# A change to a kernel

A Trainium2 kernel in Tile for eight cores. Each change is traced through the code before it is run; then its result is given, and at the end why.

## The inputs

From the reference program:

~~~python
D_MODEL = 1024
BATCH = 1
SEQ = 1024
DEPTH = 2
GRID_W = 64
CTX_LEN = 256
HEAD_DIM = 64
N_HEADS_TOTAL = D_MODEL // HEAD_DIM
A_HEADS = N_HEADS_TOTAL // 2
A_KV_HEADS = A_HEADS // 4
A_REP = A_HEADS // A_KV_HEADS
B_HEADS = N_HEADS_TOTAL // 4
C_HEADS = N_HEADS_TOTAL // 4
DIFF_DIM = HEAD_DIM // 2
WIN_H_MAX = 8
WIN_W = 16
Q_BLOCK = 128
FFN_DIM = ((8 * D_MODEL // 3 + 127) // 128) * 128
ROPE_THETA = 10000.0
EPS = 1e-6
IN_SIZES = (A_HEADS * HEAD_DIM, A_KV_HEADS * HEAD_DIM, A_KV_HEADS * HEAD_DIM,
            B_HEADS * HEAD_DIM, B_HEADS * HEAD_DIM, B_HEADS * HEAD_DIM,
            C_HEADS * HEAD_DIM, C_HEADS * HEAD_DIM, C_HEADS * HEAD_DIM)
IN_COLS = A_HEADS * HEAD_DIM + 2 * A_KV_HEADS * HEAD_DIM + 3 * B_HEADS * HEAD_DIM + 3 * C_HEADS * HEAD_DIM
kernel_name = "hybrid_gqa_natten_diffattn_convffn_prefix"
_drawn_inputs = setup_float32
def setup_float32(seed: int = 0) -> dict:
    key = jax.random.key(0)
    ks = jax.random.split(key, 26)
    D = D_MODEL
    def nrm(k, shape, s):
        return jax.random.normal(k, shape, jnp.float32) * s
    return {
        "x": nrm(ks[0], (BATCH, SEQ, D), 1.0),
        "c": nrm(ks[1], (BATCH, D), 1.0),
        "ctx": nrm(ks[2], (BATCH, CTX_LEN, D), 1.0),
        "c_ctx": nrm(ks[3], (D,), 1.0),
        "w_ada": nrm(ks[4], (DEPTH, D, 6 * D), 0.5 * D ** -0.5),
        "b_ada": nrm(ks[5], (DEPTH, 6 * D), 0.01),
        "g_norm1": 1.0 + nrm(ks[6], (DEPTH, D), 0.01),
        "w_in": nrm(ks[7], (DEPTH, D, IN_COLS), D ** -0.5),
        "gq_a": 1.0 + nrm(ks[8], (DEPTH, HEAD_DIM), 0.01),
        "gk_a": 1.0 + nrm(ks[9], (DEPTH, HEAD_DIM), 0.01),
        "gq_b": 1.0 + nrm(ks[10], (DEPTH, HEAD_DIM), 0.01),
        "gk_b": 1.0 + nrm(ks[11], (DEPTH, HEAD_DIM), 0.01),
        "rpb_b": nrm(ks[12], (DEPTH, B_HEADS, 2 * WIN_H_MAX - 1, 2 * WIN_W - 1), 0.02),
        "gq_c": 1.0 + nrm(ks[13], (DEPTH, DIFF_DIM), 0.01),
        "gk_c": 1.0 + nrm(ks[14], (DEPTH, DIFF_DIM), 0.01),
        "lambda_q1": nrm(ks[15], (DEPTH, DIFF_DIM), 0.1),
        "lambda_k1": nrm(ks[16], (DEPTH, DIFF_DIM), 0.1),
        "lambda_q2": nrm(ks[17], (DEPTH, DIFF_DIM), 0.1),
        "lambda_k2": nrm(ks[18], (DEPTH, DIFF_DIM), 0.1),
        "g_subln": 1.0 + nrm(ks[19], (DEPTH, 2 * DIFF_DIM), 0.01),
        "w_out": nrm(ks[20], (DEPTH, D, D), D ** -0.5),
        "g_norm2": 1.0 + nrm(ks[21], (DEPTH, D), 0.01),
        "w_up": nrm(ks[22], (DEPTH, D, 2 * FFN_DIM), D ** -0.5),
        "conv_w": nrm(ks[23], (DEPTH, 3, 2 * FFN_DIM), 3 ** -0.5),
        "conv_b": nrm(ks[24], (DEPTH, 2 * FFN_DIM), 0.01),
        "w_down": nrm(ks[25], (DEPTH, FFN_DIM, D), FFN_DIM ** -0.5),
    }
def setup_float32(seed=0):
    import zlib
    import numpy as np
    out = dict(_drawn_inputs(seed))
    spreads = {}
    factors = {'b_ada': 3.761,
     'g_norm1': 8.0,
     'gq_a': 8.0,
     'gk_a': 8.0,
     'gq_b': 8.0,
     'gk_b': 8.0,
     'rpb_b': 30.382,
     'gq_c': 8.0,
     'gk_c': 8.0,
     'lambda_q1': 8.0,
     'lambda_k1': 8.0,
     'lambda_q2': 8.0,
     'lambda_k2': 8.0,
     'g_subln': 42.158,
     'g_norm2': 8.0,
     'conv_b': 8.0}
    for name, (base, spread) in spreads.items():
        noise = np.random.default_rng([zlib.crc32(name.encode()), seed]).standard_normal(out[name].shape)
        drawn = base * np.exp(spread * noise) if base else spread * noise
        out[name] = __import__('jax').numpy.asarray(drawn.astype(out[name].dtype))
    for name, factor in factors.items():
        out[name] = (out[name] * factor).astype(out[name].dtype)
    return out
def setup_inputs():
    return {k: jnp.asarray(v).astype(jnp.bfloat16) for k, v in setup_float32(0).items()}
~~~

## The kernel

This version passes the check below. Parts that the changes do not touch are left out, as marked.

~~~python
import math
import numpy as np
import concourse.bass as bass
from concourse import mybir
BF = mybir.dt.bfloat16
F16 = mybir.dt.float16
F32 = mybir.dt.float32
ACTF = mybir.ActivationFunctionType
ALU = mybir.AluOpType
AX = mybir.AxisListType
ET = mybir.EngineType
GRP = [list(range(8))]
ALL = ("core_a", "core_b", "hbm")
EPS = 1e-6
P = 128
NT = 160
FFT = 22
# ... lines 18 to 43 left out
def _mask_table():
    m = np.full((8, 128, 640), -1e30, np.float32)
    for p in range(8):
        r0 = 2 * _win_start(p)
        for q in range(128):
            r, c = 2 * p + q // 64, q % 64
            rs = min(max(r - 4, 0), 8)
            cs = min(max(c - 8, 0), 48)
            for kr in range(rs, rs + 8):
                j = kr - r0
                assert 0 <= j < 10
                m[p, q, j * 64 + cs:j * 64 + cs + 16] = 0.0
# ... lines 56 to 59 left out
def kernel(tc, ins, outs):
    nc = tc.nc
    V, S, G, T = nc.vector, nc.scalar, nc.gpsimd, nc.tensor
# ... lines 63 to 81 left out
    with ExitStack() as es:
        cp = es.enter_context(tc.sbuf_pool(name="cst", bufs=1))
        ar = es.enter_context(tc.sbuf_pool(name="ar", bufs=1))
        wk = es.enter_context(tc.sbuf_pool(name="wk", bufs=1))
        pp = es.enter_context(tc.psum_pool(name="ps", bufs=1))
        dr = es.enter_context(tc.tile_pool(name="dr", bufs=1, space=bass.MemoryType.DRAM))
        def pt(name="pt"):
            return pp.tile([P, 512], F32, name=name, tag="t", bufs=6)
        def po(name="po"):
            return pp.tile([P, 512], F32, name=name, tag="o", bufs=2)
        def aft(a, b):
            tc.add_manual_dep(a.ins, b.ins.name, mybir.DependencyInfo(mybir.DependencyClass.Sync, mybir.DependencyReason.DATA), reason="load order")
        def mm(out, lhsT, rhs, start=True, stop=True):
            return T.matmul(out, lhsT=lhsT, rhs=rhs, start=start, stop=stop)
        def order(a, b):
            tc.add_manual_dep(a.ins, b.ins.name, mybir.DependencyInfo(mybir.DependencyClass.NoSync, mybir.DependencyReason.DATA), reason="table order")
# ... lines 98 to 101 left out
        rowA = cp.tile([28, 128], BF, name="rowA")
        rowB = cp.tile([44, 128], BF, name="rowB")
        cbft = cp.tile([P, 384], BF, name="cbft")
        c16t = cp.tile([P, 1280], F16, name="c16t")
        nc.sync.dma_start(out=rowA[0:8], in_=ins["c"][0, :].rearrange("(k f) -> k f", f=128))
        nc.scalar.dma_start(out=rowA[8:16], in_=ins["c_ctx"][:].rearrange("(k f) -> k f", f=128))
        nc.scalar.dma_start(out=rowA[16:28], in_=ins["b_ada"][:, :].rearrange("l (k f) -> (l k) f", f=128))
        nc.scalar.dma_start(out=cbft[:], in_=d_cbf[:, :])
        wada = [ar.tile([P, 8, 768], BF, name="wada0", offset=40960)]
        nc.sync.dma_start(out=wada[0][:], in_=ins["w_ada"][0].rearrange("(k p) n -> p k n", p=P))
        xin = ar.tile([P, 1024], BF, name="xin", offset=65536)
        nc.sync.dma_start(out=xin[:], in_=ins["x"][0])
        cin = ar.tile([32, 1024], BF, name="cin", offset=67584)
        nc.sync.dma_start(out=cin[:], in_=ins["ctx"][0])
        nc.scalar.dma_start(out=c16t[:], in_=d_c16[:, :])
        tload = S.preload_act_table_set(LNEXP)
        for nm, r, n in (("g_norm1", 0, 16), ("g_norm2", 16, 16)):
            nc.gpsimd.dma_start(out=rowB[r:r + n], in_=ins[nm][:, :].rearrange("l (k f) -> (l k) f", f=128))
        GR = {}
        r = 32
        for nm, d in (("gq_a", 64), ("gk_a", 64), ("gq_b", 64), ("gk_b", 64), ("gq_c", 32), ("gk_c", 32)):
            GR[nm] = r
# ... lines 124 to 135 stand in the diff
        win = {}
        pid = nc.sync.partition_id()
        rope = cp.tile([P, 4, NT], F32, name="rope")
        nc.sync.dma_start(out=rope[:], in_=d_rope[bass.ds(pid, 1)].rearrange("o p a t -> (o p) a t"))
        ident16 = c16t[:, 0:128]
        b64, b32 = c16t[:, 128:256], c16t[:, 256:384]
        identb, onesb, flipb = cbft[:, 0:128], cbft[:, 128:256], cbft[:, 256:384]
        def sel(i, b):
            o = 384 + i * 224 + b * 32
            return c16t[:, o:o + 96]
        ones32 = cp.tile([P, 128], F32, name="ones32")
        G.memset(ones32[:], 1.0)
        mp64 = [cp.tile([P, 4, 65], F16, name="mp64_%d" % i) for i in range(2)]
        mp96 = [cp.tile([P, 4, 97], F16, name="mp96_%d" % i) for i in range(2)]
        mpx64 = cp.tile([P, 3, 65], F16, name="mpx64")
        mpx96 = cp.tile([P, 2, 97], F16, name="mpx96")
        for t in mp64 + mp96 + [mpx64, mpx96]:
            G.memset(t[:], 0.0)
        kABm = cp.tile([P, 6, NT], F16, name="kABm")
        G.memset(kABm[64:128], 1.0)
        kCm = cp.tile([P, 8, NT], F16, name="kCm")
        G.memset(kCm[96:128], 1.0)
        vm = cp.tile([P, 10, 66], F16, name="vm")
        G.memset(vm[:], 1.0)
        vcm = cp.tile([32, 10, 66], F16, name="vcm")
        G.memset(vcm[:], 1.0)
        hal = cp.tile([P, 10, 8, 4], F16, name="hal")
        G.memset(hal[:], 0.0)
        QA = cp.tile([P, 8, NT], F16, name="QA")
        QB = cp.tile([P, 4, NT], F16, name="QB")
        QC = cp.tile([P, 8, NT], F16, name="QC")
# ... lines 167 to 171 left out
        tp = pp.tile([P, 1024], BF, name="tpv", tag="t", bufs=6)
# ... lines 173 to 175 left out
        for hf in range(2):
            tp = pp.tile([P, 4, 256], BF, name="tpx", tag="t", bufs=6)
# ... lines 178 to 185 left out
        V.tensor_scalar(se[:], se[:], 1.0, None, op0=ALU.add)
        V.reciprocal(se[:], se[:])
        V.tensor_tensor(sc0[:], vecA[:, 0:16], se[:], ALU.mult)
        mv = cp.tile([P, 8, 4], F16, name="mv")
# ... lines 190 to 193 left out
        def modulation(l):
            ps = pt("psm")
            for j in range(6):
                for k in range(8):
                    mm(ps[:, j * 4:j * 4 + 4], wada[l][:, k, j * 128:(j + 1) * 128], mv[:, k, :], k == 0, k == 7)
            pm = cp.tile([P, 6, 2], F32, name="pm%d" % l)
            psv = ps[:, 0:24].rearrange("p (j s) -> p j s", s=4)
            pa = cp.tile([P, 6, 2], F32, name="pa%d" % l)
            V.tensor_tensor(pa[:], psv[:, :, 0:2], vecA[:, 16 + 6 * l:22 + 6 * l].unsqueeze(2).to_broadcast([P, 6, 2]), ALU.add)
            V.tensor_tensor(pm[:], psv[:, :, 2:4], pa[:], ALU.add)
            return pm
        def mod_bcast(l, pm):
            mod = cp.tile([P, 8, 12], F32, name="mod%d" % l)
            with tc.collective(replica_groups=GRP, shared_outs=[mod[:]], sems=1) as cc:
                inc = cc.remote_dma_broadcast_einops(mod[:], pm[:].rearrange("p j s -> p (j s)"), remote_sem=cc.sems[0], repeat="R p f -> S p R f")
                cc.wait_inc(cc.sems[0], inc, acquire=[mod[:]])
                tr = cc.triggers[-1]
            mods.append(mod[:].rearrange("p r (j s) -> p (r j) s", s=2))
            return tr
        tr0 = mod_bcast(0, modulation(0))
        load_win(0, win, ("akv", "bkv", "ckv", "qa", "bq", "cq"), tr0)
        gq = {}
        gsc = cp.tile([P, 12], F32, name="gsc")
        tp = pp.tile([P, 1024], BF, name="tpw", tag="t", bufs=6)
        T.transpose(tp[:, 0:44], rowB[:], identb[0:44, 0:44])
        V.tensor_copy(vec[:], tp[:, 0:44])
        for j, (nm, sc) in enumerate((("gq_a", 0.125), ("gk_a", 1.0), ("gq_b", 0.125), ("gk_b", 1.0), ("gq_c", 32 ** -0.5), ("gk_c", 1.0))):
            V.tensor_scalar(gsc[:, 2 * j:2 * j + 2], vec[:, GR[nm]:GR[nm] + 2], sc, None, op0=ALU.mult)
            for l in range(2):
                gq[nm, l] = gsc[:, 2 * j + l:2 * j + l + 1]
        lrow = cp.tile([1, 384], BF, name="lrow")
        for j, nm in enumerate(("lambda_q1", "lambda_k1", "lambda_q2", "lambda_k2")):
            nc.gpsimd.dma_start(out=lrow[0:1, 0:256].rearrange("o (l j d) -> o l j d", l=2, d=32)[:, :, j, :], in_=ins[nm][:, :].unsqueeze(0))
        nc.gpsimd.dma_start(out=lrow[0:1, 256:384], in_=ins["g_subln"][:, :].rearrange("l d -> (l d)").unsqueeze(0))
# ... lines 228 to 239 left out
        R = dr.tile([4232], BF, name="R")
# ... lines 241 to 247 left out
        def load_raw(l):
            bt = wk.tile([P, 4, 10, 64], BF, name="braw%d" % l, tag="braw")
            for i in range(2):
                off = (r0s - pid) * 62 + (256 + l * 1860 + (7 - i) * 31 + 15 - 63)
# ... lines 252 to 267 left out
        ps = pt("psl")
# ... lines 269 to 286 left out
        def new_bias(l):
            biases.append(wk.tile([P, 4, 640], BF, name="bias%d" % l, tag="bias"))
        def build_bias(l, h):
            rawv = braw[l][:, h].rearrange("p j c -> p (j c)")
            dst = biases[l][:, h, :]
            for a, b in ((0, 512), (512, 640)):
                ps = pt("psb")
# ... lines 294 to 299 left out
        class Norm:
# ... lines 301 to 306 left out
            def scales(self):
                l, c0 = self.l, self.c0
# ... lines 309 to 311 left out
            def square(self, m0, n=1):
                S.activation(self.sq[:, m0:m0 + n, :self.W], xT[:, m0:m0 + n, :self.W], ACTF.Square)
            def summed(self, m):
                mm(self.ps[:, :self.W], onesb, self.sq[:, m, :self.W], m == 0, m == 7)
            def rstd(self):
                W = self.W
# ... lines 318 to 328 left out
            def apply(self, out, ox, oc, lo=None):
                W = self.W
# ... lines 331 to 362 left out
        nrm = None
        for l in range(2):
            last = l == 1
            W = 128 if last else NT
# ... lines 367 to 370 left out
            if nrm is None:
                nrm = Norm(0, 1, NT)
# ... lines 373 to 390 left out
            class Heads:
# ... lines 392 to 396 left out
                def proj(self, tiles, uselo=False):
                    Wn = self.Wn
                    for part in range(2 if uselo else 1):
                        hx = (h16, hlo)[part]
                        for j, (w, cs) in tiles:
                            for k in range(8):
                                mm(self.pv[:, j, :Wn], w[:, k, cs:cs + 128], hx[:, k, :Wn], self.first, j == self.n - 1 and k == 7 and part == uselo)
                                self.first = False
                def square(self):
                    n, Wn = self.n, self.Wn
                    self.sq = wk.tile([P, 3, NT], F16, name="sqh", tag="sqh", bufs=2)
                    S.activation(self.sq[:, 0:n, :Wn], self.pv[:, 0:n, :Wn], ACTF.Square, scale=1.0 / 16)
                def stat(self):
                    n, Wn = self.n, self.Wn
                    self.sv = pt("ss")[:, 0:480].rearrange("p (n t) -> p n t", t=NT)
                    mm(self.sv[:, 0:n, :Wn], self.blk, self.sq[:, 0:n, :Wn])
                    rs = self.rs = wk.tile([P, 3, NT], F32, name="rsh", tag="rsh", bufs=2)
                    S.activation(rs[:, 0:n, :Wn], self.sv[:, 0:n, :Wn], ACTF.Ln, bias=epst[:])
                    S.activation(rs[:, 0:n, :Wn], rs[:, 0:n, :Wn], ACTF.Exp, scale=-0.5)
                def rope(self, j0, n, g, which):
                    Wn = self.Wn
                    qn = wk.tile([P, 3, NT], F32, name="qn", tag="qn", bufs=2)
                    V.scalar_tensor_tensor(out=qn[:, 0:n, :Wn], in0=self.pv[:, j0:j0 + n, :Wn], scalar=g, in1=self.rs[:, j0:j0 + n, :Wn], op0=ALU.mult, op1=ALU.mult)
                    shf = wk.tile([P, 3, NT], F32, name="shf", tag="shf", bufs=2)
                    V.stream_shuffle(out=shf[:, 0:n, :Wn], in_=qn[:, 0:n, :Wn], mask=[i ^ 1 for i in range(32)])
                    t2 = wk.tile([P, 3, NT], F32, name="t2", tag="t2", bufs=2)
                    G.tensor_tensor(t2[:, 0:n, :Wn], shf[:, 0:n, :Wn], rope[:, which + 1, :Wn].unsqueeze(1).to_broadcast([P, n, Wn]), ALU.mult)
                    V.tensor_tensor(qn[:, 0:n, :Wn], qn[:, 0:n, :Wn], rope[:, which, :Wn].unsqueeze(1).to_broadcast([P, n, Wn]), ALU.mult)
                    return qn, t2
                def do_A(self, j0, n, g, dest, head0, between=None):
                    Wn = self.Wn
                    qn, t2 = self.rope(j0, n, g, 0)
                    if between is not None:
                        between()
                    for par in range(2):
                        sl = slice(64 * par, 64 * par + 64)
                        V.tensor_tensor(dest[0:64, head0 + par:head0 + 2 * n:2, :Wn], qn[sl, 0:n, :Wn], t2[sl, 0:n, :Wn], ALU.add)
                def do_B(self, j0, n, g, dest, head0):
                    Wn = self.Wn
                    for par in range(2):
                        sl = slice(64 * par, 64 * par + 64)
                        V.scalar_tensor_tensor(out=dest[0:64, head0 + par:head0 + 2 * n:2, :Wn], in0=self.pv[sl, j0:j0 + n, :Wn], scalar=g[sl], in1=self.rs[sl, j0:j0 + n, :Wn], op0=ALU.mult, op1=ALU.mult)
                def do_C1(self, g):
                    Wn = self.Wn
                    qn, t2 = self.rope(0, 2, g, 2)
                    V.tensor_tensor(qn[:, 0:2, :Wn], qn[:, 0:2, :Wn], t2[:, 0:2, :Wn], ALU.add)
                    hi = self.hi = wk.tile([P, 2, NT], F16, name="chi", tag="chi", bufs=2)
                    S.copy(hi[:, :, :Wn], qn[:, 0:2, :Wn])
                    lw = self.lw = wk.tile([P, 2, NT], F16, name="clo", tag="clo", bufs=2)
                    V.tensor_tensor(lw[:, :, :Wn], qn[:, 0:2, :Wn], hi[:, :, :Wn], ALU.subtract)
                def do_C2(self, dest, hb, lb):
                    Wn = self.Wn
                    for m0, n in ((0, 3), (3, 3), (6, 2)):
                        ps = pt("psc")
                        for m in range(m0, m0 + n):
                            c0 = (m - m0) * NT
                            mm(ps[0:96, c0:c0 + Wn], sel(m % 4, hb), self.hi[:, m // 4, :Wn], True, False)
                            mm(ps[0:96, c0:c0 + Wn], sel(m % 4, lb), self.lw[:, m // 4, :Wn], False, True)
                        src = ps[0:96, 0:480].rearrange("p (n t) -> p n t", t=NT)[:, 0:n, :Wn]
# ... lines 456 to 459 left out
            def vproj(vt, a, b, np_, part):
                ps = pt("pv")
                if part == 0:
                    for (w, cs, c0, n) in ((win["akv"], 128, 0, 128), (win["bkv"], 256, 128, 256)):
                        for k in range(8):
                            mm(ps[0:np_, c0:c0 + n], h16[:, k, a:b], w[:, k, cs:cs + n], k == 0, k == 7)
                    S.copy(vt[0:np_, 0:6, 0:64], ps[0:np_, 0:384].rearrange("p (n d) -> p n d", d=64))
                else:
                    for k in range(8):
                        mm(ps[0:np_, 0:256], h16[:, k, a:b], win["ckv"][:, k, 256:512], k == 0, k == 7)
                    S.copy(vt[0:np_, 6:10, 0:64], ps[0:np_, 0:256].rearrange("p (n d) -> p n d", d=64))
            wi = win
            gath = tc.collective(replica_groups=GRP, shared_outs=[kABf, kCf, vr[:], vcr[:]], sems=4)
            gc = gath.__enter__()
            gw, gtr = [], []
            def send(o, m):
                i = len(gw)
                gw.append((i, gc.remote_dma_broadcast_einops(o, m, remote_sem=gc.sems[i], repeat="R p f -> S p R f"), o))
                gtr.append(gc.triggers[-1])
            ka = Heads(3, NT, b64)
            ka.proj(((0, (wi["akv"], 0)), (1, (wi["bkv"], 0)), (2, (wi["bkv"], 128))))
            ka.square()
# ... lines 482 to 484 left out
            ka.do_A(0, 1, gq["gk_a", l], kABm, 0, lambda: ka.do_B(1, 2, gq["gk_b", l], kABm, 2))
            send(kABf, kABm[:].rearrange("p h t -> p (h t)"))
            send(vr[:], vm[:].rearrange("p n d -> p (n d)"))
            kc = Heads(2, NT, b32)
            kc.proj(((0, (wi["ckv"], 0)), (1, (wi["ckv"], 128))), lo)
            kc.square()
            vproj(vcm, 128, 160, 32, 0)
            kc.stat()
            vproj(vcm, 128, 160, 32, 1)
            send(vcr[:], vcm[:].rearrange("p n d -> p (n d)"))
# ... lines 495 to 506 stand in the diff
            kc.do_C2(kCm, 3, 4)
            send(kCf, kCm[:].rearrange("p h t -> p (h t)"))
            for i, inc, o in gw:
                gc.wait_inc(gc.sems[i], inc, acquire=[o])
            gath.__exit__(None, None, None)
            trig = gtr[-1]
            q1 = Heads(3, W, b64)
            q1.proj(((0, (wi["qa"], 384)), (1, (wi["bq"], 0))))
            q0.stat()
            q1.proj(((2, (wi["bq"], 128)),))
            q1.square()
# ... lines 518 to 520 left out
            for q4 in range(4):
                nc.sync.dma_start(out=vct[32 * q4:32 * q4 + 32], in_=vcr[:, q4:8:4, :])
            for s in range(2):
                src = ins["w_out"][l].rearrange("(a s h f) n -> s f a h n", a=2, s=2, h=4)[s]
                for a in (0, 1):
                    d = nc.sync.dma_start(out=wo[64 * s:64 * s + 64, 4 * a:4 * a + 4, :], in_=src[:, a])
                    aft(d, trig)
            load_wu(0)
            if l == 0:
                wada.append(ar.tile([P, 8, 768], BF, name="wada1", offset=28672))
                nc.sync.dma_start(out=wada[1][:], in_=ins["w_ada"][1].rearrange("(k p) n -> p k n", p=P))
# ... lines 532 to 537 stand in the diff
            O16 = wk.tile([P, 8 * NT], F16, name="O16", tag="sq8")[:, 0:1024].rearrange("p (k s d) -> p k s d", k=8, s=2)
            oc = wk.tile([P, 4, 64], F32, name="oc", tag="oc")
            xA = kABx[:].rearrange("p h r t -> p h (r t)")
            xC = kCx[:].rearrange("p h r t -> p h (r t)")
            def subln(ocv, dst):
                sq = wk.tile([P, 4, 64], F32, name="sqo", tag="sqo")
                n = ocv.shape[1]
                G.tensor_tensor(sq[:, 0:n], ocv, ocv, ALU.mult)
                rr = wk.tile([P, 4], F32, name="rr", tag="rr")
                V.tensor_reduce(out=rr[:, 0:n], in_=sq[:, 0:n], axis=AX.X, op=ALU.add)
                S.activation(rr[:, 0:n], rr[:, 0:n], ACTF.Ln, scale=1.0 / 64, bias=epst[:])
                S.activation(rr[:, 0:n], rr[:, 0:n], ACTF.Exp, scale=-0.5)
                G.tensor_tensor(sq[:, 0:n], ocv, rr[:, 0:n].unsqueeze(2).to_broadcast([P, n, 64]), ALU.mult)
                G.tensor_tensor(dst, sq[:, 0:n], gsubs[l][:].unsqueeze(1).to_broadcast([P, n, 64]), ALU.mult)
            class Quad:
                def __init__(self, ty, g, idx):
                    self.ty, self.g = ty, g
                    self.D = 96 if ty == "C" else 64
                    self.R = P
# ... lines 557 to 581 left out
                def M(self, u):
                    D, ty, Kr = self.D, self.ty, self.Kr
                    if u == 0:
                        self.nm = wk.tile([P, 4, 3], F32, name="nm", tag="nm", bufs=3)
                    nm = self.nm
                    qx = self.Q[:, self.q0 + u, 0:128]
                    if ty == "B":
                        sx = pt("sx")
                        mm(sx[:], identb, bias[:, u, 0:512], True, False)
                        mm(sx[:], qx, Kr[:, bass.ds(rv, 4), 2 + u, 0:128], False, True)
                        V.tensor_reduce(out=nm[:, u, 0:1], in_=sx[:], axis=AX.X, op=ALU.max, negate=True)
                        sx = pt("sx")
                        mm(sx[:, 0:128], identb, bias[:, u, 512:640], True, False)
                        mm(sx[:, 0:128], qx, Kr[:, bass.ds(rv + 4, 1), 2 + u, 0:128], False, True)
                        mm(sx[:, 128:384], qx, xA[:, 2 + u, :])
                        V.tensor_reduce(out=nm[:, u, 1:2], in_=sx[:, 0:384], axis=AX.X, op=ALU.max, negate=True)
                    else:
                        ki = self.kidx(u)
                        for hf in range(2):
                            sx = pt("sx")
                            mm(sx[:], qx, Kr[:, 4 * hf:4 * hf + 4, ki, 0:128])
                            V.tensor_reduce(out=nm[:, u, hf:hf + 1], in_=sx[:], axis=AX.X, op=ALU.max, negate=True)
                        if u % 2 == 1:
                            sc_ = pt("sc")
                            for v in (u - 1, u):
                                mm(sc_[:, (v % 2) * 256:(v % 2) * 256 + 256], self.Q[:, self.q0 + v, 0:128], self.Kx[:, self.kidx(v), :])
                            V.tensor_reduce(out=nm[:, u - 1:u + 1, 2], in_=sc_[:].rearrange("p (a b) -> p a b", a=2), axis=AX.X, op=ALU.max, negate=True)
                    if u == 3:
                        n = 2 if ty == "B" else 3
                        V.tensor_reduce(out=self.mp[:, :, D], in_=nm[:, :, 0:n], axis=AX.X, op=ALU.min)
                def Mfin(self):
                    D = self.D
                    mr = pt("mr")
                    for u in range(4):
                        mm(mr[0:D + 1, u * 128:(u + 1) * 128], self.mp[:, u, :], ident16)
                    S.copy(self.Q[D:D + 1, self.q0:self.q0 + 4, 0:128], mr[D:D + 1, :].rearrange("p (u t) -> p u t", u=4))
                def E(self, kt):
                    D, Q, q0, ty = self.D, self.Q, self.q0, self.ty
                    st = pt("st")
                    if ty == "A":
                        mm(st[:], self.kt_ap(0, kt), Q[:, q0:q0 + 4, 0:128])
                    else:
                        for u in range(4):
                            w = ty == "B" and kt < self.nkx
                            mm(st[:, u * 128:(u + 1) * 128], self.kt_ap(u, kt), Q[:, q0 + u, 0:128], True, not w)
                            if w:
                                mm(st[:, u * 128:(u + 1) * 128], bias[:, u, kt * 128:(kt + 1) * 128], identb, False, True)
                    pe = wk.tile([P, 512], F16, name="pe", tag="pe", bufs=12)
# ... lines 630 to 651 left out
            class CtxQuad:
# ... lines 653 to 658 left out
                def M(self, i):
# ... lines 660 to 666 left out
                    elif i == 1:
                        sA = pt("sA")
                        for g in range(2):
                            mm(sA[:, g * 256:(g + 1) * 256], self.qax[0:64, g, :], xA[0:64, g, :])
                        V.tensor_reduce(out=nx[:, 0:2], in_=sA[:].rearrange("p (a b) -> p a b", a=2), axis=AX.X, op=ALU.max, negate=True)
                    else:
                        sC = pt("sC")
                        for h in range(4):
                            for m in range(2):
                                mm(sC[32 * h:32 * h + 32, m * 256:(m + 1) * 256], QC[0:96, 2 * h + m, 128:160], xC[0:96, 2 * h + m, :])
# ... lines 677 to 679 left out
                def Mfin(self):
                    mr = pt("mrc")
                    for j in range(3):
                        mm(mr[0:65, j * 128:(j + 1) * 128], mpx64[:, j, :], ident16)
                    S.copy(QA[64:65, :, 128:160], mr[64:65, 0:256].rearrange("p (u t) -> p u t", t=32))
                    S.copy(QB[64:65, :, 128:160], mr[64:65, 256:384].rearrange("p (u t) -> p u t", t=32))
                    mr = pt("mrd")
                    for j in range(2):
                        mm(mr[0:97, j * 128:(j + 1) * 128], mpx96[:, j, :], ident16)
                    for j in range(2):
                        S.copy(QC[96:97, j:8:2, 128:160], mr[96:97, j * 128:(j + 1) * 128].rearrange("p (u t) -> p u t", t=32))
                def E(self, set_):
                    st = pt("stc")
                    for c in range(2):
                        rk = slice(128 * c, 128 * c + 128)
                        if set_ < 2:
                            mm(st[:, c * 128:(c + 1) * 128], xA[:, set_, rk], QA[:, 4 * set_:4 * set_ + 4, 128:160])
                        else:
                            for h in range(4):
                                o_ = st[:, c * 128 + 32 * h:c * 128 + 32 * h + 32]
                                if set_ == 2:
                                    mm(o_, xA[:, 2 + h, rk], QB[:, h, 128:160])
                                else:
                                    m = 2 * h + set_ - 3
                                    mm(o_, xC[:, m, rk], QC[:, m, 128:160])
                    S.activation(self.pc[:, set_].rearrange("p c t -> p (c t)"), st[:, 0:256], ACTF.Exp)
                def PV(self, set_):
                    if set_ == 0:
                        self.o = po("ocx")
                    o, pc = self.o, self.pc
                    for h in range(1 if set_ < 2 else 4):
                        for c in range(2):
                            if set_ < 2:
                                mm(o[:, set_ * 66:set_ * 66 + 65], pc[:, set_, c, :], vct[:, c, set_ * 66:set_ * 66 + 65], c == 0, c == 1)
                            else:
                                blk = (2 + h) if set_ == 2 else (6 + h)
                                mm(o[32 * h:32 * h + 32, set_ * 66:set_ * 66 + 65], pc[:, set_, c, 32 * h:32 * h + 32], vct[:, c, blk * 66:blk * 66 + 65], c == 0, c == 1)
                def N(self):
# ... lines 718 to 720 left out
                    V.tensor_scalar(rc[:, 4:5], rc[:, 4:5], lams[l][:], None, op0=ALU.mult)
                    V.tensor_tensor(self.O16c[:, 0:3, :], ov[:, 0:3, 0:64], rc[:, 0:3].unsqueeze(2).to_broadcast([P, 3, 64]), ALU.mult)
                    ot = wk.tile([P, 4, 64], F32, name="otc", tag="ot", bufs=2)
                    V.tensor_tensor(ot[:, 0:2], ov[:, 3:5, 0:64], rc[:, 3:5].unsqueeze(2).to_broadcast([P, 2, 64]), ALU.mult)
                    occ = wk.tile([P, 1, 64], F32, name="occ", tag="occ")
                    G.tensor_tensor(occ[:], ot[:, 0:1], ot[:, 1:2], ALU.subtract)
                    subln(occ[:], self.O16c[:, 3:4, :])
            OT = wk.tile([P, 8, NT], F16, name="OT", tag="hlo")
            def out_half(hf):
                tp = pp.tile([P, 4, 128], F16, name="tpo", tag="t", bufs=6)
# ... lines 731 to 733 left out
            def out_ctx(O16c):
                tp = pp.tile([P, 2, 128], F16, name="tpoc", tag="t", bufs=6)
# ... lines 736 to 739 left out
            if not last:
                cq_ = CtxQuad()
                quads.append(cq_)
            quads.append(Quad("C", 1, 1))
            events = {}
            def at(pos, f, *a):
                events.setdefault(pos, []).append((f, a))
            def x_copy(d, s_):
                G.tensor_copy(d[:].rearrange("p h r t -> p r h t"), s_[:, :, :, 128:160])
            hcol = [None]
            def halo_entry():
                o = [halv]
                if l == 0:
                    o.append(mod1[:])
                hcol[0] = tc.collective(replica_groups=GRP, shared_outs=o, sems=2)
                hcol.append(hcol[0].__enter__())
            if l == 0:
                mod1 = cp.tile([P, 8, 12], F32, name="mod1")
                pm1 = []
                mods.append(mod1[:].rearrange("p r (j s) -> p (r j) s", s=2))
            def mod1_send():
# ... lines 761 to 768 stand in the diff
            at(-10, qc.square)
            at(-8, q1.do_A, 0, 1, gq["gq_a", l], QA, 6, lambda: q1.do_B(1, 2, gq["gq_b", l], QB, 0))
            at(-6, qc.stat)
            for h in range(4):
                at(-5 + 2 * h, build_bias, l, h)
            at(2, qc.do_C1, gq["gq_c", l])
            at(4, x_copy, kCx, kCr)
            at(7, qc.do_C2, QC, 2, 0)
            if l == 0:
                at(12, late_setup)
# ... lines 779 to 784 stand in the diff
                for u in range(q.nM):
                    at(start - 13 + 2 * u, q.M, u)
                at(start - 3, q.Mfin)
                for kt in range(q.nk):
                    at(start + kt, q.E, kt)
                    at(start + kt + LAG, q.PV, kt)
                at(start + q.nk - 1 + LAG, q.N)
                if q is quads[-1]:
                    at(start + 5, out_half, 0)
                if not last and q is quads[-1]:
                    at(start + 9, out_ctx, cq_.O16c)
                start += q.nk
            for pos in sorted(events):
                for f, a in events[pos]:
                    f(*a)
            if not last:
# ... lines 801 to 811 stand in the diff
                V.scalar_tensor_tensor(out=xT[:, m, 0:128], in0=ps[:, 0:128], scalar=mod[:, 8 * chunk + m, 0:1], in1=xT[:, m, 0:128], op0=ALU.mult, op1=ALU.add)
                if not last:
                    V.scalar_tensor_tensor(out=xT[:, m, 128:160], in0=ps[:, cx:cx + 32], scalar=mod[:, 8 * chunk + m, 1:2], in1=xT[:, m, 128:160], op0=ALU.mult, op1=ALU.add)
            big = [pt("pwo") for _ in range(4)]
            psm = [big[m // 2][:, (m % 2) * 160:(m % 2) * 160 + 160] for m in range(8)]
            for m in range(8):
                for k in range(4):
                    mm(psm[m][:, :W], wo[:, k, m * 128:(m + 1) * 128], OT[:, k, :W], k == 0 and m % 2 == 0, False)
            out_half(1)
            nrm = Norm(l, 2, W)
            nrm.scales()
            for m in range(8):
                for k in range(4, 8):
                    mm(psm[m][:, :W], wo[:, k, m * 128:(m + 1) * 128], OT[:, k, :W], False, k == 7 and m % 2 == 1)
                if m % 2 == 1:
                    for mm_ in (m - 1, m):
                        resid(psm[mm_], mm_, 2, 128)
                        nrm.square(mm_)
                    if m >= 3:
                        nrm.summed(m - 3)
                        nrm.summed(m - 2)
            nrm.summed(6)
            nrm.summed(7)
            nrm.rstd()
            hm = wk.tile([P, 8, 4], F16, name="hm", tag="hm")
            if last:
                V.memset(hm[:], 0.0)
            nrm.edges(hm)
            cc = hcol[1]
            inc = cc.remote_dma_broadcast_einops(halv, hm[:].rearrange("p k c -> p (k c)"), remote_sem=cc.sems[0], repeat="R p f -> S p R f")
            cc.wait_inc(cc.sems[0], inc, acquire=[halv])
            hcol[0].__exit__(None, None, None)
            h2 = wk.tile([P, 8, 164], F16, name="h2", tag="h16")
            nrm.apply(h2, 1, 131)
            tsilu = S.preload_act_table(ACTF.Silu)
            pv_ = nc.vector.partition_id()
            hl = hal[:, bass.ds(pv_, 1)].rearrange("p o k c -> p (o k) c")
            hr = hal[:, bass.ds(pv_ + 2, 1)].rearrange("p o k c -> p (o k) c")
            V.tensor_copy(h2[:, :, 0:1], hl[:, :, 1:2])
            V.tensor_copy(h2[:, :, 129:130], hr[:, :, 0:1])
# ... lines 852 to 866 stand in the diff
                    i = 2 * ci + j
                    ps = pt("pu")
                    for u in range(2):
                        for k in range(8):
                            mm(ps[:, u * 164:u * 164 + W2], wu[:, k, u * 256 + j * 128:u * 256 + j * 128 + 128], h2[:, k, :W2], k == 0, k == 7)
                    ys = []
                    for u in range(2):
                        m = u * FFT + i
                        y = wk.tile([P, 256], F32, name="y%d" % u, tag="pe", bufs=12)
                        S.activation(y[:, :Wc], ps[:, u * 164 + 1:u * 164 + 1 + Wc], ACTF.Identity, scale=cw(l, 1, m), bias=cb(l, m))
                        ys.append(y)
                    for tap in (0, 2):
                        for u in range(2):
                            V.scalar_tensor_tensor(out=ys[u][:, :Wc], in0=ps[:, u * 164 + tap:u * 164 + tap + Wc], scalar=cw(l, tap, u * FFT + i), in1=ys[u][:, :Wc], op0=ALU.mult, op1=ALU.add)
                    if pend is not None:
                        finish_up(pend)
                    pend = (i, ys)
                if last and ci in (1, 2, 3, 4):
# ... lines 885 to 892 stand in the diff
                        tp = pt("tpx2")
                        for m in range(4):
                            T.transpose(tp[:, m * 128:(m + 1) * 128], xT[:, 4 * hf + m, 0:128], id32[:])
                        S.copy(xtok[:, hf * 512:hf * 512 + 512], tp[:])
                    else:
                        tp = pt("tpg")
# ... lines 899 to 945 stand in the diff
            region.__exit__(None, None, None)
~~~

## The check

Each version is built for the chip and then run in the instruction-level simulator with its race detector on. The run must end, and the outputs must be finite and agree with the reference within bounds. A version can fail by a data race, a semaphore race, a deadlock, NaN or inf, wrong values, a read of memory that it has not written, or a refusal by the build. The simulator fills memory that was never written with NaN and refuses most reads of bytes that still belong to an earlier tile. Tile gives a tile its slot at its first write; tiles of one tag take their slots in the order in which the code first writes them, while other ready work may be reordered; a deadlock over slots is found when the kernel is built. The race detector takes semaphore waits and drains, with what follows from them, as order. Queue order serves between TensorE's matmuls and transposes, except in the row-tile case below; on another engine it does not order a compute instruction's write after an earlier compute instruction's read, whatever the distance. It also counts as data races, when nothing orders them, two engines on one PSUM bank and 32-partition quadrant, reads included; two matmuls from different row tiles of one tiling mode into one bank and quadrant; and two Pool instructions in which different Q7 cores both read or both write the same 16 partitions, the cores being counted from each operand's start partition. A wait on an engine's compute instruction covers its earlier compute instructions. Most reads of SBUF or PSUM bytes last written under another tensor's name are refused, padding included.

## Change 1, to the kernel above

~~~diff
--- before.py
+++ after.py
@@ -124,12 +124,13 @@
             n = 128 // d
             nc.gpsimd.dma_start(out=rowB[r:r + 2].rearrange("p (j d) -> p j d", d=d), in_=ins[nm][:, :].unsqueeze(1).to_broadcast([2, n, d]))
             r += 2
-        WIN = {"ckv": (1792, 512, 0), "akv": (512, 256, 8192), "cq": (1536, 256, 12288), "bkv": (1024, 512, 16384),
-               "qa": (0, 512, 24576), "bq": (768, 256, 32768)}
+        WCOL = {"ckv": (1792, 512), "akv": (512, 256), "cq": (1536, 256), "bkv": (1024, 512), "qa": (0, 512), "bq": (768, 256)}
+        WOFF = [{"ckv": 0, "akv": 8192, "cq": 12288, "bkv": 16384, "qa": 24576, "bq": 32768},
+                {"akv": 16384, "bkv": 20480, "ckv": 28672, "cq": 36864, "qa": 0, "bq": 8192}]
         def load_win(l, w, names, after=None):
             for nm in names:
-                c0, n, off = WIN[nm]
-                w[nm] = ar.tile([P, 8, n], BF, name="win_%s%d" % (nm, l), offset=off)
+                c0, n = WCOL[nm]
+                w[nm] = ar.tile([P, 8, n], BF, name="win_%s%d" % (nm, l), offset=WOFF[l][nm])
                 d = nc.sync.dma_start(out=w[nm][:], in_=ins["w_in"][l, :, c0:c0 + n].rearrange("(k p) n -> p k n", p=P))
                 if after is not None:
                     aft(d, after)
@@ -495,12 +496,18 @@
             kc.do_C1(gq["gk_c", l])
             wo = ar.tile([P, 8, 1024], BF, name="wo%d" % l, offset=0)
             wus = {}
-            WUOFF = [16384, 24576, 32768, 93184]
+            WUOFF = [16384, 24576, 32768, 90112, 40960, 76800, 0, 8192, 90112, 40960, 76800]
+            WDOFF = [49152, 56320, 60416, 64512, 68608, 72704, 84992, 100608] + ([24576, 28672, 32768] if last else [49152, 56320, 60416])
+            wds = {}
             def load_wu(ci):
-                t = ar.tile([P, 8, 512], BF, name="wu%d_%d" % (l, ci), offset=WUOFF[ci % 4])
+                t = ar.tile([P, 8, 512], BF, name="wu%d_%d" % (l, ci), offset=WUOFF[ci])
                 for u in range(2):
                     nc.sync.dma_start(out=t[:, :, u * 256:(u + 1) * 256], in_=ins["w_up"][l, :, u * 2816 + ci * 256:u * 2816 + ci * 256 + 256].rearrange("(k p) n -> p k n", p=P))
                 wus[ci] = t
+            def load_wd(ci):
+                t = ar.tile([P, 2, 1024], BF, name="wd%d_%d" % (l, ci), offset=WDOFF[ci])
+                nc.sync.dma_start(out=t[:], in_=ins["w_down"][l, ci * 256:ci * 256 + 256, :].rearrange("(k p) n -> p k n", p=P))
+                wds[ci] = t
             q0 = Heads(3, W, b64)
             q0.proj(((0, (wi["qa"], 0)), (1, (wi["qa"], 128)), (2, (wi["qa"], 256))))
             q0.square()
@@ -532,6 +539,7 @@
             else:
                 load_wu(1)
                 load_wu(2)
+                load_wu(3)
             halv = hal[:, 1:9].rearrange("p r k c -> p r (k c)")
             new_bias(l)
             bias = biases[l]
@@ -761,8 +769,8 @@
                 cc = hcol[1]
                 inc = cc.remote_dma_broadcast_einops(mod1[:], pm1[0][:].rearrange("p j s -> p (j s)"), remote_sem=cc.sems[1], repeat="R p f -> S p R f")
                 cc.wait_inc(cc.sems[1], inc, acquire=[mod1[:]])
-                load_wu(1)
-                load_wu(2)
+                for ci in (1, 2, 3):
+                    load_wu(ci)
             at(-14, x_copy, kABx, kABr)
             at(-12, qc.proj, ((0, (wi["cq"], 0)),), lo)
             at(-10, qc.proj, ((1, (wi["cq"], 128)),), lo)
@@ -779,6 +787,10 @@
                 at(14, lambda: pm1.append(modulation(1)))
                 at(18, mod1_send)
             at(12, halo_entry)
+            def mid_loads():
+                load_wu(4)
+                load_wd(0)
+            at(30, mid_loads)
             start = 0
             LAG = 3
             for qi, q in enumerate(quads):
@@ -801,11 +813,11 @@
                 G.memset(QA[64:65], 0.0)
                 G.memset(QB[64:65], 0.0)
                 G.memset(QC[96:97], 0.0)
-            load_wu(3)
-            wd = ar.tile([P, FFT, 1024], BF, name="wd%d" % l, offset=40960)
-            def load_wd(k0, n, after=None):
-                d = nc.sync.dma_start(out=wd[:, k0:k0 + n, :], in_=ins["w_down"][l, k0 * 128:(k0 + n) * 128, :].rearrange("(k p) n -> p k n", p=P))
-            load_wd(0, 7)
+            load_wd(1)
+            load_wd(2)
+            load_wu(5)
+            for ci in range(3, 8):
+                load_wd(ci)
             W2 = 130 if last else 164
             mod = mods[l]
             def resid(ps, m, chunk, cx):
@@ -852,15 +864,34 @@
             if not last:
                 V.tensor_copy(h2[:, :, 130:131], hl[:, :, 3:4])
                 V.tensor_copy(h2[:, :, 163:164], hr[:, :, 2:3])
-            hid = ar.tile([P, FFT, 162], F16, name="hid%d" % l, offset=86016)
+            load_wu(6)
+            load_wu(7)
             Wc = W2 - 2
+            hid = []
+            for ci in range(11):
+                if ci < 8:
+                    t = wk.tile([P, 960], F16, name="hid%d" % ci, tag=("qn", "shf", "t2", "rsh")[ci // 2], bufs=2)
+                else:
+                    t = ar.tile([P, 324], F16, name="hid%d_%d" % (ci, l), offset=53248 + 672 * (ci - 8))
+                hid.append(t[:, 0:324].rearrange("p (j t) -> p j t", j=2))
             def finish_up(pend):
                 i, ys = pend
                 silu = S.activation(ys[1][:, :Wc], ys[1][:, :Wc], ACTF.Silu)
-                G.tensor_tensor(hid[:, i, :Wc], ys[0][:, :Wc], ys[1][:, :Wc], ALU.mult)
+                G.tensor_tensor(hid[i // 2][:, i % 2, :Wc], ys[0][:, :Wc], ys[1][:, :Wc], ALU.mult)
             pend = None
             if not last:
                 win = {}
+                dn = [pt("dn"), pt("dn"), po("dn")]
+                def down(ci, ms=range(8), stop=False):
+                    for m in ms:
+                        o_ = dn[m // 3][:, (m % 3) * 162:(m % 3) * 162 + Wc]
+                        for j in range(2):
+                            mm(o_, wds[ci][:, j, m * 128:(m + 1) * 128], hid[ci][:, j, :Wc], ci == 0 and j == 0 and m % 3 == 0, stop and j == 1 and m in (2, 5, 7))
+            else:
+                dn = {0: pt("dn")}
+                def down(ci, c0, c1, start=False, stop=False):
+                    for j in range(2):
+                        mm(dn[c0][:, 0:c1 - c0], hid[ci][:, j, 0:128], wds[ci][:, j, c0:c1], start and j == 0, stop and j == 1)
             for ci in range(11):
                 wu = wus[ci]
                 for j in range(2):
@@ -885,8 +916,8 @@
                     hf = ci % 2
                     if ci < 3:
                         if ci == 1:
-                            xtok = ar.tile([P, 1024], F32, name="xtok", offset=0)
-                            gtok = ar.tile([P, 1024], F32, name="gtok", offset=4096)
+                            xtok = ar.tile([P, 1024], F32, name="xtok", offset=16384)
+                            gtok = ar.tile([P, 1024], F32, name="gtok", offset=20480)
                             dg = wk.tile([P, 8, 128], F32, name="dg", tag="tn")
                             for m in range(8):
                                 G.tensor_scalar(dg[:, m, :], id32[:], mod[:, 40 + m, 0:1], None, op0=ALU.mult)
@@ -899,47 +930,68 @@
                         for m in range(4):
                             mm(tp[:, m * 128:(m + 1) * 128], ones32[:], dg[:, 4 * hf + m, :])
                         S.copy(gtok[:, hf * 512:hf * 512 + 512], tp[:])
-                if ci + 4 < 11:
-                    load_wu(ci + 4)
-                if ci in (0, 2, 4):
-                    load_wd(7 + 5 * (ci // 2), 5)
+                if 3 <= ci <= 8:
+                    if last:
+                        down(ci - 3, 0, 512, ci == 3)
+                    else:
+                        down(ci - 3)
+                if ci in (3, 4, 5):
+                    load_wu(ci + 5)
+                    load_wd(ci + 5)
                 if not last:
-                    if ci == 8:
-                        load_win(1, win, ("ckv", "akv"))
-                    if ci == 9:
-                        load_win(1, win, ("bkv",))
+                    load_win(1, win, {2: ("akv", "bkv"), 4: ("ckv",), 5: ("cq",), 6: ("qa",), 7: ("bq",)}.get(ci, ()))
             finish_up(pend)
             if not last:
-                load_win(1, win, ("cq", "qa", "bq"))
                 load_raw(1)
                 tload = S.preload_act_table_set(LNEXP)
                 nrm = Norm(1, 1, NT)
                 nrm.scales()
-            if not last:
-                for m in range(8):
-                    ps = pt("pd")
-                    for k in range(FFT):
-                        mm(ps[:, :Wc], wd[:, k, m * 128:(m + 1) * 128], hid[:, k, :Wc], k == 0, k == FFT - 1)
-                    resid(ps, m, 5, 130)
-                    nrm.square(m)
-                    if m >= 1:
-                        nrm.summed(m - 1)
+                down(6)
+                down(7)
+                done = -1
+                for ms in ((0, 1, 2), (3, 4, 5), (6, 7)):
+                    for ci in (8, 9, 10):
+                        down(ci, ms, ci == 10)
+                    while done >= 0 and done < ms[0]:
+                        nrm.summed(done)
+                        done += 1
+                    done = max(done, 0)
+                    for m in ms:
+                        resid(dn[m // 3][:, (m % 3) * 162:(m % 3) * 162 + 162], m, 5, 130)
+                        nrm.square(m)
+                nrm.summed(6)
             else:
-                every = [ar.tile([P, 8, 256], BF, name="every%d" % c, offset=8192 + 4096 * c) for c in range(4)]
-                with tc.collective(replica_groups=GRP, shared_outs=[e[:] for e in every], sems=4) as cc:
-                    for c in range(4):
-                        cs = slice(c * 256, c * 256 + 256)
-                        ps = pt("pd")
-                        for k in range(FFT):
-                            mm(ps[:, 0:256], hid[:, k, 0:128], wd[:, k, cs], k == 0, k == FFT - 1)
+                PC = ((0, 256), (256, 512), (512, 768), (768, 896), (896, 1024))
+                every = [ar.tile([P, 8, b - a], BF, name="every%d" % a, offset=16 * a) for a, b in PC]
+                with tc.collective(replica_groups=GRP, shared_outs=[e[:] for e in every], sems=5) as cc:
+                    def emit(c):
+                        a, b = PC[c]
+                        cs, n = slice(a, b), b - a
                         of = wk.tile([P, 256], F32, name="of", tag="pe", bufs=12)
-                        om = wk.tile([P, 256], BF, name="om", tag="om", bufs=4)
-                        V.tensor_tensor(of[:], ps[:, 0:256], gtok[:, cs], ALU.mult)
-                        V.tensor_tensor(om[:], of[:], xtok[:, cs], ALU.add)
-                        inc = cc.remote_dma_broadcast_einops(every[c][:], om[:], remote_sem=cc.sems[c], repeat="R p f -> S p R f")
+                        om = wk.tile([P, 256], BF, name="om", tag="om", bufs=5)
+                        V.tensor_tensor(of[:, :n], dn[0 if c < 2 else a][:, (a if c < 2 else 0):(a if c < 2 else 0) + n], gtok[:, cs], ALU.mult)
+                        V.tensor_tensor(om[:, :n], of[:, :n], xtok[:, cs], ALU.add)
+                        inc = cc.remote_dma_broadcast_einops(every[c][:], om[:, :n], remote_sem=cc.sems[c], repeat="R p f -> S p R f")
                         cc.wait_inc(cc.sems[c], inc, acquire=[every[c][:]])
-                for c in range(4):
-                    nc.sync.dma_start(out=outs[0][0].rearrange("(r p) n -> p r n", p=P)[:, :, c * 256:c * 256 + 256], in_=every[c][:])
+                    for a in (512, 768, 896):
+                        dn[a] = pt("dn")
+                    for ci in (6, 7, 8):
+                        down(ci, 0, 512)
+                    for ci in range(9):
+                        down(ci, 512, 768, ci == 0)
+                    for ci in (9, 10):
+                        down(ci, 0, 512, stop=ci == 10)
+                    emit(0)
+                    emit(1)
+                    for ci in (9, 10):
+                        down(ci, 512, 768, stop=ci == 10)
+                    emit(2)
+                    for c in (3, 4):
+                        for ci in range(11):
+                            down(ci, PC[c][0], PC[c][1], ci == 0, ci == 10)
+                        emit(c)
+                for c, (a, b) in enumerate(PC):
+                    nc.sync.dma_start(out=outs[0][0].rearrange("(r p) n -> p r n", p=P)[:, :, a:b], in_=every[c][:])
             if not last:
                 nrm.summed(7)
                 nrm.rstd()
~~~

### Trace

1. The diff, hunk by hunk.
   - `WIN` splits into `WCOL` and the per-layer offsets `WOFF`.
   - `WUOFF` and `WDOFF` give each `wu` and `wd` chunk an arena offset, and `load_wd(ci)` makes chunk tiles.
   - `load_wu(3)` moves early, into the layer 1 preloads and into `mod1_send`.
   - `mid_loads` at position 30 loads wu4 and wd0.
   - After the quads, wd1 to wd7 and wu5 are loaded. After the halo copies, wu6 and wu7 are loaded.
   - `hid` becomes eight `wk` tiles on the tags qn, shf, t2 and rsh, plus three arena tiles.
   - `dn` accumulators are added on the PSUM tags t and o.
   - `xtok` and `gtok` move to 16384 and 20480.
   - The up loop now carries `down`, the late loads and the layer 1 window loads.
   - The tail is rewritten. `every` has five pieces, there are five semaphores, and `om` has five buffers.

2. Sizes and window offsets. `[P, 8, 512]` bf16 is 8192 bytes, so "akv" and "cq" (256 columns) take 4096 each and the three 512-column windows 8192 each, with "bq" 4096.
   - Layer 0 has the same offsets as before.
   - Layer 1 is qa 0..8192, bq 8192..12288, akv 16384..20480, bkv 20480..28672, ckv 28672..36864, cq 36864..40960. These are disjoint.

3. Does a layer 1 window land on a live `wu`? The loads come at the end of trip ci, after that trip's matmuls.
   - At ci=2, akv and bkv cover 16384..28672, which is wu0 and half of wu1, read at trips 0 and 1.
   - At ci=4, ckv covers the rest of wu1 and half of wu2 (trip 2). At ci=5, cq covers the end of wu2.
   - At ci=6, qa covers wu6 (0..8192), just read. At ci=7, bq covers wu7.
   - Names are filled into the fresh `win = {}` before layer 1 binds `wi = win`. All six appear in the dictionary.

4. In layer 1 the code writes `load_wu(2)` (32768..40960) before `qc.proj` reads cq at 36864. Can that read find overwritten bytes? Tile releases a tile after all its accessors, so the wu2 DMA must wait for the projection. Does the projection wait for wu2? Its operands are cq and `h16`, and wu2 is first read in the up loop, so there is no cycle. Layer 0 has the same form: cq at 12288 under `wo` at 0..16384.

5. `wu` reuse in the up loop. Offsets are wu3 90112..98304, wu4 40960..49152, wu5 76800..84992, wu6 0..8192 and wu7 8192..16384.
   - wu6 and wu7 replace `wo`, whose last matmuls stand in the residual block above them.
   - `if ci in (3, 4, 5): load_wu(ci + 5)` puts wu8 on wu3, wu9 on wu4 and wu10 on wu5, each after its predecessor's reading trip.
   - Chunks 0 to 10 are all loaded before use: 0; 1 to 3; 4; 5; 6 and 7; 8 to 10.

6. `wd` tiles, 4096 bytes each: wd0 49152..53248, wd1 56320, wd2 60416, wd3 64512, wd4 68608, wd5 72704..76800, wd6 84992..89088, wd7 100608..104704. None meets a concurrent `wu`.
   - Layer 0: at ci=3 `down(0)` reads wd0, then `load_wd(8)` takes 49152. ci=4 and 5 do the same for wd1/wd9 and wd2/wd10.
   - Layer 1 rereads every chunk for later columns, so all eleven must survive. wd8 to wd10 sit at 24576, 28672 and 32768..36864, over wu1 and wu2, already read; the first eight are not replaced.
   - `xtok` and `gtok` fill 16384..24576 from ci=1, over wu0, and end where wd8 begins.

7. The arena tiles at 40960 and above held gathered keys and values during attention; their declarations are left out. What the print does show is that `mid_loads` comes after the wait on the gather, so remote writes have arrived, and the `x` copies have moved the context keys. A later local reader would only delay the DMA through the release, as long as it does not itself wait for that DMA or for work behind it. The other new high loads are written after all quads. The old arena reached at least 93184+8192=101376 and the new one reaches 104704. With the extra `om` buffer (512 bytes), growth is at most 3840 bytes, and the total cannot be formed.

8. `hid` in the `wk` pool: `[P, 960]` fp16 is 1920 bytes, equal to `[P, 3, 160]` fp32. The tags `"qn", "shf", "t2", "rsh"` with `ci // 2` take exactly two tiles each for ci 0..7, with bufs=2. The last earlier users are the query heads, done before the up loop. Layer 1's users wait for `down(0..7)`, which needs nothing from layer 1. hid8 to hid10 lie at 53248, 53920 and 54592, 648 bytes each, ending at 55240, below wd1 at 56320. The view is 324 = 2*162; `finish_up` writes `:Wc` and `down` reads `:Wc` (layer 0) or 0:128 with Wc=128 (layer 1). No unwritten column is read.

9. Is each `hid` chunk written before `down`? `pend` lags one step: after trip 3, entries 0..6 are finished, and `down(0)` needs 0 and 1. At ci=8, `down(5)` needs 10 and 11. Chunks 6 to 10 follow the final `finish_up(pend)`.

10. PSUM in layer 0: `dn` has two t banks and one o bank. Tag t has six slots, so four remain for "pu". `o` has two slots and attention is over. Three outputs of 162 columns use 486 of 512. Does the missing start on m=1 and m=2 lose data? The start at m=0, ci=0, j=0 clears the bank's bits. The Trainium skill's PSUM page states that a flagless matmul then overwrites where bits are clear and adds where set, and that TensorE matmuls complete in program order. So m=1 overwrites once and then adds, and no second start occurs in the bank before its end.

11. Layer 0 tail: (0,1,2) gets ci 8, 9, 10, and VectorE then reads `dn[0]` while PE moves to `dn[1]`, another bank. `resid` uses columns 0:128 and 130:162 of a 162-wide slice, matching Wc=162. `done` runs -1 to 0, then sums 0..2, then 3..5; `nrm.summed(6)` and the later `nrm.summed(7)` complete eight, with start at 0 and stop at 7. Every `square` precedes its sum.

12. Layer 1 tail: `dn[0]` takes chunks 0..5 in the loop (ci=3 starts), then 6, 7, 8, then 9 and 10 with stop. Columns 512:768 get 0..8, then 9 and 10. The last two ranges get all eleven, each in its own bank. Four t banks are held of six, and the transposes are finished. `emit` indexes `dn[0]` at a=0 and 256, else `dn[a]` at 0. Operands are SBUF fp16 and bf16 into fp32 PSUM, and VectorE reads one PSUM input each time.

13. Could remote writes into `every` strike a core still using those bytes? The offsets 16*a give 0..16384 exactly, over wu6 and wu7. The collective is entered after the up loop with all five tiles as `shared_outs`, as the earlier four stood over `wu` bytes. Semaphore c serves only piece c, with one increment and one wait; `om` has five slots for five sends. Output slices cover 0..1024 without a gap, and each DMA follows the acquire.

14. No fault found. The riskiest new access is the flagless partial accumulation in shared `dn` banks across the up loop; the start condition `ci == 0 and j == 0 and m % 3 == 0`, met first in each bank, closes it. What remains open is the high arena end near 104704 and the unprinted attention buffers. The forecast is a pass.

Verdict before the run: it passes the check (chance of passing: 79 in 100).

### Result

The version passed the check.

## Why change 1 passed

A near version deadlocked:

~~~text
concourse.bass_interp.DeadlockException: Deadlock detected!
Tile wd1_8_4280 (needed by I-4281, InstDMACopy from kernel.py::509) is waiting for a slot of tag 'offset=49152 bytes=4096 bufs=1 align_bytes=32' of pool 'ar' (bufs=1); all of that tag's slots are held by wd1_0_3618.
If the tiles on a line above must be live at the same time, raise bufs= for their tag or give some of them another tag.
If tiles on the same bytes must be live at the same time, give one of them other bytes, for example with offset= or a larger ring window.
Core 0, ins I-4345, InstDMACopy from kernel.py::505 deadlocked waiting for instruction I-4281, InstDMACopy from kernel.py::509 to start in instruction I-4345
[cut]
~~~

From that version to this one (the hunks that bear on the fault; one other is left out):

~~~diff
--- before.py
+++ after.py
@@ -498,5 +498,5 @@
             wus = {}
             WUOFF = [16384, 24576, 32768, 90112, 40960, 76800, 0, 8192, 90112, 40960, 76800]
-            WDOFF = [49152, 56320, 60416, 64512, 68608, 72704, 84992, 100608, 49152, 56320, 60416]
+            WDOFF = [49152, 56320, 60416, 64512, 68608, 72704, 84992, 100608] + ([24576, 28672, 32768] if last else [49152, 56320, 60416])
             wds = {}
             def load_wu(ci):
@@ -889,8 +889,8 @@
                             mm(o_, wds[ci][:, j, m * 128:(m + 1) * 128], hid[ci][:, j, :Wc], ci == 0 and j == 0 and m % 3 == 0, stop and j == 1 and m in (2, 5, 7))
             else:
-                dn = [pt("dn"), pt("dn")]
+                dn = {0: pt("dn")}
                 def down(ci, c0, c1, start=False, stop=False):
                     for j in range(2):
-                        mm(dn[c0 // 512][:, c0 % 512:c0 % 512 + c1 - c0], hid[ci][:, j, 0:128], wds[ci][:, j, c0:c1], start and j == 0, stop and j == 1)
+                        mm(dn[c0][:, 0:c1 - c0], hid[ci][:, j, 0:128], wds[ci][:, j, c0:c1], start and j == 0, stop and j == 1)
             for ci in range(11):
                 wu = wus[ci]
@@ -965,8 +970,10 @@
                         of = wk.tile([P, 256], F32, name="of", tag="pe", bufs=12)
                         om = wk.tile([P, 256], BF, name="om", tag="om", bufs=5)
-                        V.tensor_tensor(of[:, :n], dn[a // 512][:, a % 512:a % 512 + n], gtok[:, cs], ALU.mult)
+                        V.tensor_tensor(of[:, :n], dn[0 if c < 2 else a][:, (a if c < 2 else 0):(a if c < 2 else 0) + n], gtok[:, cs], ALU.mult)
                         V.tensor_tensor(om[:, :n], of[:, :n], xtok[:, cs], ALU.add)
                         inc = cc.remote_dma_broadcast_einops(every[c][:], om[:, :n], remote_sem=cc.sems[c], repeat="R p f -> S p R f")
                         cc.wait_inc(cc.sems[c], inc, acquire=[every[c][:]])
+                    for a in (512, 768, 896):
+                        dn[a] = pt("dn")
                     for ci in (6, 7, 8):
                         down(ci, 0, 512)
@@ -978,9 +985,9 @@
                     emit(1)
                     for ci in (9, 10):
-                        down(ci, 512, 768)
+                        down(ci, 512, 768, stop=ci == 10)
                     emit(2)
                     for c in (3, 4):
                         for ci in range(11):
-                            down(ci, PC[c][0], PC[c][1], stop=c == 4 and ci == 10)
+                            down(ci, PC[c][0], PC[c][1], ci == 0, ci == 10)
                         emit(c)
                 for c, (a, b) in enumerate(PC):
~~~

The place most easily broken is the late `w_down` chunks in layer 1. The arena gives one slot per offset, and a new tile there waits until every accessor of the old one is done.

In layer 1, `down` runs by column range. Chunk 0 is read for 0:512 inside the up loop, then again by `down(ci, 512, 768, ci == 0)` and by the loop over `PC[c]` after the loop. The near version put chunk 8 at 49152 for both layers. Its load needed wd1_0 released, but wd1_0 still had readers after `down(8, 0, 512)`, a read of chunk 8 itself. Chunk 8 waited on chunk 0's last readers, and those came later in PE order than chunk 8's first reader. The message names the slot wait: wd1_8 waiting for offset 49152, held by wd1_0. Its last line shows another way in which the cycle closes: I-4345 comes from line 505, the DMA in `load_wu`, and waits for I-4281, the chunk 8 load at line 509, to start. Both are issued on `nc.sync`, and of the `w_up` loads only wu9 and wu10 are written after that load; trips 9 and 10 need them, and chunk 0's later reads are written after the up loop.

`+ ([24576, 28672, 32768] if last else [49152, 56320, 60416])` prevents it: layer 1's chunks 8 to 10 replace `wu` bytes read at trips 1 and 2. Layer 0 may keep the reuse, because `down(ci - 3)` reads all eight column blocks at once, so chunk 0 is finished at trip 3. `every` at `offset=16 * a` ends at 16384, clear of the relocated chunks, which begin at 24576. The other printed hunks change PSUM tiles and matmul flags, not the arena slot that the message names. The slot rule comes from the message and the stated check.

The trace in hindsight. The forecast was right. Step 6 decided it: "Layer 1 rereads every chunk for later columns, so all eleven must survive", with wd8 to wd10 over wu1 and wu2, already read. That is the slot conflict the near version hit, though step 14 ranked the flagless `dn` accumulation as riskier.

Step 7 is right in its bound: 104704 less 101376 is 3328, plus 512 for `om` is 3840. It is wrong that the other new high loads are all written after the quads: `load_wu(3)`, at 90112..98304, is written before them in layer 1 and in `mod1_send`, at position 18, in layer 0. It is also wrong that remote writes have arrived because `mid_loads` stands after the gather's wait. `wait_inc` executes nothing here; it declares the count, and this core's later accesses to the acquired buffers wait for it. A load over such a buffer is held by the release of the old tile, after the readers that did wait. Step 13 errs in a detail: of the earlier four `every` tiles, the two at 8192 and 12288 stood over `wo`, and only the two at 16384 and 20480 over `wu` bytes.

Steps 7 and 14 rested on left-out attention buffers and an unformed total; the pass settles both for the build and the simulator. The question of the shared `dn` banks in step 10 is settled there too, not on the chip.

To carry over. When a loop order is changed so that weight chunks are reread for later output columns, and the engines' order is fixed, as under `tc.manual_schedule`, check each chunk that reuses a chunk's offset: its first reader must not precede, on the same engine, the old chunk's last reader, and its load must not stand, on its DMA queue, ahead of a load on which that last reader depends.
